# A change to a kernel

A Trainium2 kernel in raw Bass. Each change is traced through the code before it is run; then its result is given, and at the end why.

## The inputs

From the reference program:

~~~python
D_MODEL = 1024
BATCH = 1
SEQ = 512
DEPTH = 2
N_MIXERS = 2
CONV_CHANNELS = D_MODEL
CONV_WIDTH = 31
HEAD_DIM = 64
HEADS_PER_GROUP = 4
DILATION_PAIRS = ((128, 1), (512, 4), (2048, 16))
N_GROUPS = len(DILATION_PAIRS)
N_HEADS = N_GROUPS * HEADS_PER_GROUP
D_ATTN = N_HEADS * HEAD_DIM
N_BUCKETS = 32
REL_MAX_DISTANCE = 2048
D_FF = -(-8 * D_MODEL // (3 * 256)) * 256
EPS = 1e-6
N_CONV_LAYERS = (DEPTH + 1) // 2
N_ATTN_LAYERS = DEPTH // 2
NEG_INF = -1e30
DEPTH_2 = 1
RET_HEADS = 8
DSA_HEADS = 8
RET_WIDTH = RET_HEADS * HEAD_DIM
DSA_WIDTH = DSA_HEADS * HEAD_DIM
MIX_WIDTH = RET_WIDTH + DSA_WIDTH
IDX_HEADS = 8
IDX_DIM = 64
TOPK_MAX = 256
RET_CHUNK = 128
Q_BLOCK = 128
D_FF_2 = 2816
CONV_WIDTH_2 = 3
ROPE_THETA = 10000.0
IN_SIZES = (RET_WIDTH, RET_WIDTH, RET_WIDTH, RET_WIDTH,
            DSA_WIDTH, HEAD_DIM, HEAD_DIM,
            IDX_HEADS * IDX_DIM, IDX_DIM, IDX_HEADS)
_drawn_inputs = setup_inputs
def setup_inputs(seed=0):
    out = dict(first_inputs(seed))
    for name, value in second_inputs(seed + 1).items():
        if name != "x":
            out[name + "_2"] = value
    return out
def setup_inputs(seed=0):
    import zlib
    import numpy as np
    out = dict(_drawn_inputs(seed))
    spreads = {}
    factors = {'conv_b_pw1': 2.685,
     'conv_ln_b': 3.103,
     'mix_norm_post_2': 3.507,
     'ffn_norm_pre_2': 3.483,
     'ffn_norm_post_2': 5.084,
     'conv_b_2': 7.058}
    for name, (base, spread) in spreads.items():
        noise = np.random.default_rng([zlib.crc32(name.encode()), seed]).standard_normal(out[name].shape)
        drawn = base * np.exp(spread * noise) if base else spread * noise
        out[name] = __import__('jax').numpy.asarray(drawn.astype(out[name].dtype))
    for name, factor in factors.items():
        out[name] = (out[name] * factor).astype(out[name].dtype)
    return out
~~~

## The kernel

This version passes the check below. Parts that the changes do not touch are left out, as marked.

~~~python
import concourse.bass as bass
from concourse import mybir
from concourse.alu_op_type import AluOpType as ALU
from contextlib import ExitStack
F32 = mybir.dt.float32
F32R = mybir.dt.float32r
ACT = mybir.ActivationFunctionType
AX = mybir.AxisListType
P = 128
SEQ = 512
D_MODEL = 1024
DT = D_MODEL // P
# ... lines 13 to 87 left out
INP_KINDS = ["kv", "iq", "iq", "aq", "aq", "rk", "rq", "rv", "rk", "rq", "rv", "rg", "rg"]
INP_BANKS = [(2, 3), (0, 1), (6, 7)] + [(0, 1)] * 9 + [(0, 3)]
# ... lines 90 to 103 left out
class Layer:
    def __init__(self, name, n, kt, base):
        self.name, self.n, self.kt, self.base = name, n, kt, base
# ... lines 107 to 109 left out
    def v(self, mult=1, add=0):
# ... lines 111 to 134 left out
def build(nc, a, out):
    layers, base = {}, 0
    for name, n, kt in LAYERS:
        layers[name] = Layer(name, n, kt, base)
        base += n
    units = base
    order = [layers[x[0]] for x in LAYERS]
    kts = [l.kt for l in order for _ in range(l.n)]
# ... lines 143 to 147 left out
    with ctx:
# ... lines 149 to 166 left out
        cmat = sb("cmat", [P, 9, P])
# ... lines 168 to 250 left out
        PS = [ctx.enter_context(nc.psum_tensor(f"PS{i}", [P, SEQ], F32)) for i in range(8)]
        AUX = PS[4:8]
# ... lines 253 to 257 left out
        ident, ones, swap, dup, dupswap, headsum = (cmat[:, i, :] for i in range(6))
        sel = [cmat[0:GROUP_HEADS, 6 + i, :] for i in range(2)]
        later = cmat[:, 8, :]
# ... lines 261 to 287 left out
        const2_in = sem("const2_in")
# ... lines 289 to 297 left out
        acc_free = sem("acc_free")
        x_ready = sem("x_ready")
# ... lines 300 to 368 left out
        f_applied = sem("f_applied")
# ... lines 370 to 436 left out
        def _(sp):
            def load(L, src, j):
                u = j.plus(L.base)
# ... lines 440 to 495 left out
                        if j - 4 in ROPE_UNITS:
                            swap_halves(j - 4)
                        if j == 10:
                            decay(0)
                            decay(1)
                        load(L, a["inp"], At(j))
                    swap_halves(9)
                    continue
                if L.name == "wout":
                    for j in range(L.n):
                        if j == 1:
                            decay(2)
                            decay(3)
                        load(L, a["wout"], At(j))
                    continue
                steps(sp, L.n, lambda j: load(L, a[L.name], j))
            for m in (0, 2, 6, 4):
                if m >= DT - POOL_LAST:
                    sp.wait_ge(x_pool, m - DT + POOL_LAST + 1)
                else:
                    sp.wait_ge(x_ready, 48 + m + 1)
                sp.dma_start(out[:, m, :], X[:, m, :]).then_inc(out_done[0], 16)
            for i in range(2):
                sp.wait_ge(out_done[i], 16 * (DT // 2))
        @block.tensor
        def _(pe):
            def after(made, base):
                return lambda k: (made, base + k + 1)
            def product(b, kt, half, k, x_hi, x_lo, bank=None, first=0, last=None):
                dst = PS[2 * b + half if bank is None else bank]
                last = kt - 1 if last is None else last
                c = k * COLS + half * P
                wh, wl = W_hi[b][:, c:c + P], W_lo[b][:, c:c + P]
                nc.tensor.matmul(dst[:], wh, x_hi[:, k, :], start=(k == first), stop=False)
                nc.tensor.matmul(dst[:], wh, x_lo[:, k, :], start=False, stop=False)
                return nc.tensor.matmul(dst[:], wl, x_hi[:, k, :], start=False, stop=(k == last))
            def products(b, kt, half, x_hi, x_lo, between=None):
                for k in range(kt):
                    last = product(b, kt, half, k, x_hi, x_lo)
                    if between is not None and k % 2 and k < kt - 1:
                        between()
                last.then_inc(acc_ready, 1)
                if between is not None:
                    between()
            def both_halves(b, kt, x_hi, x_lo, ready):
                for k in range(kt):
                    pe.wait_ge(*ready(k))
                    for half in range(2):
                        last = product(b, kt, half, k, x_hi, x_lo)
                        if k == kt - 1:
                            last.then_inc(acc_ready, 1)
            def unit(L, j, x_hi, x_lo, ready=None, between=None, beside_second=None):
                u = j.plus(L.base)
                pe.wait_ge(w_lo, u.v(1, 1))
                if u.i is not None or u.c >= 2:
                    pe.wait_ge(acc_free, u.v(1, -1))
                if ready is not None:
                    both_halves(u.parity, L.kt, x_hi, x_lo, ready)
                    return
                products(u.parity, L.kt, 0, x_hi, x_lo, between)
                products(u.parity, L.kt, 1, x_hi, x_lo, between or beside_second)
            def rms_sum(n):
                if n:
                    pe.wait_ge(std_made, n)
                pe.wait_ge(ss_made, SS_BASE[n] + SS_ADDS[n])
                nc.tensor.matmul(AUX[0][:], ones, SSUM[:], start=True, stop=True).then_inc(stat_ready, 1)
            def token_sum(n):
                pe.wait_ge(std_made, n)
                for part in range(3):
                    if part == 0:
                        pe.wait_ge(ss_made, SS_BASE[n] + SS_ADDS[n])
                    else:
                        pe.wait_ge(sq_made, 8 * n + 6 + part)
                    src = (SSUM, SQ[:, 0, :], SQ[:, 1, :])[part]
                    for b in range(4):
                        last = nc.tensor.matmul(AUX[0][:, b:b + 1], tokens(src, b), ones[:, 0:1],
                                                start=(part == 0 and b == 0), stop=(part == 2 and b == 3))
                last.then_inc(stat_ready, 1)
            def first_sum():
                pe.wait_ge(ss_made, SS_ADDS[MIX0])
# ... lines 576 to 581 stand in the diff
                last.then_inc(made, 1)
            def linear(name, x_hi=H_hi, x_lo=H_lo, ready=None, norm=None, beside_last=None):
                L = layers[name]
                def step(j):
                    first = j.i is None and j.c == 0
                    last = j.i is None and j.c == L.n - 1
                    unit(L, j, x_hi, x_lo, ready if first else None, None, beside_last if last else None)
                    if first and norm is not None:
                        rms_sum(norm)
                steps(pe, L.n, step, first=1)
            pe.wait_ge(const_in, 16)
            def bias_products():
                pe.wait_ge(tab_in, 32)
                pe.wait_ge(pads_set, 2)
                pe.wait_ge(const2_in, 16)
                pe.wait_ge(acc_free, layers["pw2"].base)
                for g in range(3):
                    nc.tensor.matmul(PS[1 + g][0:GROUP_HEADS, 0:DIAG], table[:, GROUP_HEADS * g:GROUP_HEADS * (g + 1)],
                                     onehot[:, g, :], start=True, stop=True).then_inc(fvec_ps, 1)
            def conv_tap(n):
                m, t = PE_TAPS[n]
                p = [x for x, _ in PE_TILES].index(m)
                c, x = n // CHUNK, n % CHUNK
                if n == 0:
                    pe.wait_ge(std_made, 1)
                if n in (0, *PE_ENDS):
                    pe.wait_ge(u_lo, p + 1)
                    pe.wait_ge(r_copied, COPIED_NORMS.index(MIX0) + 1)
                    if p == 2:
                        pe.wait_ge(conv_pe_taken, 1)
                if x == 0:
                    pe.wait_ge(diag_made, c + 1)
                d_hi, d_lo = D_hi[c % 3][:, x, :], D_lo[c % 3][:, x, :]
                x_hi, x_lo = UP_hi[:, p % 2, t:t + SEQ], UP_lo[:, p % 2, t:t + SEQ]
                nc.tensor.matmul(AUX[p % 2][:], d_hi, x_hi, start=n in (0, *PE_ENDS), stop=False)
                nc.tensor.matmul(AUX[p % 2][:], d_hi, x_lo, start=False, stop=False)
                nc.tensor.matmul(AUX[p % 2][:], d_lo, x_hi, start=False, stop=t == CONV_WIDTH - 1).then_inc(conv_pe, 1)
            L = layers["pw1"]
            for k in range(L.kt):
                if k == 0:
                    pe.wait_ge(first_lo, 1)
                if k == DT // 2:
                    pe.wait_ge(w_lo, 1)
                pe.wait_ge(h_lo_made, k + 1)
                for half in range(2):
                    last = product(0, L.kt, half, k, H_hi, H_lo)
                    if k == L.kt - 1:
                        last.then_inc(acc_ready, 1)
            for j in range(1, L.n):
                pe.wait_ge(w_lo, j + 1)
                if j >= 2:
                    pe.wait_ge(acc_free, j - 1)
                for half in range(2):
                    for k in range(L.kt):
                        last = product(j % 2, L.kt, half, k, H_hi, H_lo)
                        if k == L.kt - 1:
                            last.then_inc(acc_ready, 1)
                        g = SLOTS * j + 8 * half + k
                        if g == SUM0_AT:
                            first_sum()
                        if g == SPREAD0_AT:
                            pe.wait_ge(r_made, MIX0 + 1)
                            token_spread(AUX[1], r_ps)
                        if g >= FIRST_TAP and g % 2 == 0:
                            conv_tap((g - FIRST_TAP) // 2)
            for n in range(TAPS_INSIDE, len(PE_TAPS)):
                conv_tap(n)
                if n == 55:
                    bias_products()
            pe.wait_ge(acc_free, L.n)
            pe.wait_ge(ln_sum, len(MEAN_POOL) - 1)
            nc.tensor.matmul(PS[0][:], ones, SSUM[:], start=True, stop=False)
            pe.wait_ge(conv_made, MADE.index(5) + 1)
            nc.tensor.matmul(PS[0][:], ones, CV[:, 5, :], start=False, stop=False)
            pe.wait_ge(conv_made, MADE.index(6) + 1)
            nc.tensor.matmul(PS[0][:], ones, CV[:, 6, :], start=False, stop=False)
            pe.wait_ge(conv_made, MADE.index(7) + 1)
            nc.tensor.matmul(PS[0][:], ones, CV[:, 7, :], start=False, stop=True).then_inc(ln_sum_ready, 1)
            pe.wait_ge(fvec_made, 3)
            for n, m in enumerate(LN_SUMS):
                if m == LN_PAIR:
                    pe.wait_ge(xc_made, DT + 1)
# ... lines 664 to 669 stand in the diff
                pe.wait_ge(acc_free, L.base)
                for k in range(L.kt + 1):
                    if k < L.kt:
                        pe.wait_ge(h_lo_made, H_BASE[FFN_PRE] + k + 1)
                        for half in range(2):
                            last = product(L.base % 2, L.kt, half, k, H_hi, H_lo)
                            if k == L.kt - 1:
                                last.then_inc(acc_ready, 1)
                    if k:
                        last = product(1 - L.base % 2, L.kt, 0, k - 1, H_hi, H_lo)
                        if k == L.kt:
                            last.then_inc(acc_ready, 1)
                for k in range(L.kt):
                    last = product(1 - L.base % 2, L.kt, 1, k, H_hi, H_lo)
                    if k == L.kt - 1:
                        last.then_inc(acc_ready, 1)
                    if k == 3:
                        pe.wait_ge(ss_made, SS_BASE[FFN_PRE] + SS_ADDS[FFN_PRE])
                        pe.wait_ge(std_made, FFN_PRE)
                        for b in range(4):
                            tok = nc.tensor.matmul(AUX[0][:, b:b + 1], tokens(SSUM, b), ones[:, 0:1], start=(b == 0), stop=(b == 3))
                        tok.then_inc(stat_ready, 1)
                pe.wait_ge(w_lo, L.base + 3)
                for half in range(2):
                    for k in range(L.kt):
                        last = product(L.base % 2, L.kt, half, k, H_hi, H_lo, 6 + half)
                        if k == L.kt - 1:
                            last.then_inc(acc_ready, 1)
                        if half == 0 and k == 2:
                            pe.wait_ge(r_made, FFN_PRE + 1)
                            token_spread(AUX[1], r_ps)
            def feed_forward(l, norm):
                if norm == FFN_PRE:
                    L = layers[f"gu{l}a"]
                    three_units(L)
                    steps(pe, L.n, lambda j: None if j.i is None and j.c < 3 else unit(L, j, H_hi, H_lo), first=3)
                else:
                    linear(f"gu{l}a", ready=after(h_lo_made, H_BASE[norm]), norm=norm)
                linear(f"dn{l}a", HID_hi, HID_lo, ready=after(hid_lo_made, gu_base[f"gu{l}a"]))
                linear(f"gu{l}b")
                linear(f"dn{l}b", HID_hi, HID_lo, ready=after(hid_lo_made, gu_base[f"gu{l}b"]))
            feed_forward(0, FFN0)
            L = layers["qkv"]
            S_BANK, T_BANK, PV_BANK, ROW_BANK = PS[2:4], PS[4:6], PS[6], PS[7]
            def evicted(kind, t):
                return 2 * QKV_UNITS.index((kind, t // 2)) + t % 2 + 1
            def value_transposes(t):
                pe.wait_ge(qkv_made, evicted("v", t))
                if t in (2, 4):
                    pe.wait_ge(row_made, t // 2)
                elif t:
                    pe.wait_ge(v_tok, t)
                for b in range(4):
                    last = nc.tensor.transpose(ROW_BANK[:, b * P:(b + 1) * P], tokens(VQK[:, t, :], b), ident)
                last.then_inc(v_t, 1)
            def dilated_scores(n):
                t, blks = JOBS[n]
                pe.wait_ge(qkv_made, evicted("k", t | 1))
                if n:
                    pe.wait_ge(l_made, 2 * n)
                for blk, c, w, keys in blks:
                    for i in range(2):
                        lo = HD * i
                        k = VQK[lo:lo + HD, 12 + t, :]
                        k = k[:, P * keys[0]:P * (keys[-1] + 1)] if t < 2 else tokens(k, blk)
                        last = nc.tensor.matmul(S_BANK[i][:, c:c + w], tokens(VQK[lo:lo + HD, 6 + t, :], blk), k,
                                                start=True, stop=True)
                        if blk == blks[-1][0]:
                            last.then_inc(s_made, 1)
            def chunks(n):
                return [(blk, c + P * i, key) for blk, c, w, keys in JOBS[n][1] for i, key in enumerate(keys)]
            def dilated_transposes(n):
                if n == 0:
                    pe.wait_ge(std_made, MIX1 + 1)
                for i in range(2):
                    pe.wait_ge(e_made, 2 * n + i + 1)
                    if n:
                        pe.wait_ge(pt_made, 2 * n + i - 1)
                    for x, (blk, c, key) in enumerate(chunks(n)):
                        last = nc.tensor.transpose(T_BANK[i][:, x * P:(x + 1) * P], LE[:, 2 * (n % 2) + i, c:c + P], ident)
# ... lines 750 to 773 left out
            def spread(t):
# ... lines 775 to 779 left out
                for b in range(4):
                    for i in range(2):
                        h = 4 * b + 2 * (t % 2) + i
                        last = nc.tensor.matmul(T_BANK[t % 2][HD * i:HD * (i + 1), b * P:(b + 1) * P],
                                                RW[:, t // 2, h:h + 1].to_broadcast([P, HD]), ident, start=True, stop=True)
# ... lines 785 to 800 left out
            for j in range(1, L.n):
                u = L.base + j
                pe.wait_ge(w_lo, u + 1)
                if j == 1:
                    pe.wait_ge(acc_free, u - 1)
# ... lines 806 to 814 left out
            pe.wait_ge(w_lo, L.base + 1)
            pe.wait_ge(l_made, 16)
            for k in range(L.kt):
# ... lines 818 to 825 left out
                for half in range(2):
                    last = product(L.base % 2, L.kt, half, k, HID_hi, HID_lo)
# ... lines 828 to 833 left out
            def kv_transposes():
                pe.wait_ge(std_made, FINAL + 1)
                for i in range(2):
                    pe.wait_ge(inp_taken, i + 1)
                    for b in range(4):
                        last = nc.tensor.transpose(AUX[i][:, b * P:(b + 1) * P], A2[i][:, b * P:(b + 1) * P], ident)
                    last.then_inc(kv_tr, 1)
            def index_scores(p):
# ... lines 842 to 848 left out
                for i in range(2):
                    lo, w = HD * i, P * (b + 1)
                    nc.tensor.matmul(AUX[(2 * p + i) % 4][:, 0:w], IQ[lo:lo + HD, t, b * P:(b + 1) * P],
# ... lines 852 to 854 left out
                w = P * (b + 1)
                if n == 0:
                    pe.wait_ge(idx_rel, 24)
                else:
                    pe.wait_ge(a_e, 2 * n)
                if b == 0:
                    pe.wait_ge(rope_made, 5 + t)
                for i in range(2):
                    nc.tensor.matmul(S_BANK[i][:, 0:w], AQ[HD * i:HD * (i + 1), t, b * P:(b + 1) * P],
                                     KK[HD * i:HD * (i + 1), 0:w], start=True, stop=True).then_inc(a_s, 1)
            def dsa_transposes(n, i):
                b, t = DSA_JOBS[n]
                pe.wait_ge(a_p, 2 * n + i + 1)
                if i:
                    pe.wait_ge(a_pt, 2 * n + 1)
                elif n:
                    pe.wait_ge(oa_made, n)
                for c in range(b + 1):
                    last = nc.tensor.transpose(TO_BANK[:, c * P:(c + 1) * P], E2[:, i, c * P:(c + 1) * P], ident)
                last.then_inc(a_pt_ps, 1)
            def dsa_values(n):
                b, t = DSA_JOBS[n]
                pe.wait_ge(a_pt, 2 * n + 2)
                for c in range(b + 1):
                    for i in range(2):
                        last = nc.tensor.matmul(TO_BANK[HD * i:HD * (i + 1), 0:P], AV[:, c, :],
                                                PT2[:, i, c * P:(c + 1) * P], start=(c == 0), stop=(c == b))
                last.then_inc(a_o, 1)
            def rv_transposes(n):
                pe.wait_ge(inp_taken, 2 * (7 if n < 2 else 10) + n % 2 + 1)
                if n >= 2:
                    pe.wait_ge(rd_made, 16)
                src = T4[(2 if n < 2 else 0) + n % 2]
                for b in range(4):
                    last = nc.tensor.transpose(RS_BANK[n % 2][:, b * P:(b + 1) * P], src[:, b * P:(b + 1) * P], ident)
                last.then_inc(rv_ps, 1)
            def ret_scores(n):
                t, mb = RET_JOBS[n]
                if n % 4 == 0:
                    pe.wait_ge(rv_tok, 2 if t < 2 else 4)
                    pe.wait_ge(rope_made, (11, 12, 15, 16)[t])
                if n:
                    pe.wait_ge(rd_made, 2 * n)
                for i in range(2):
                    lo = HD * i
                    nc.tensor.matmul(RS_BANK[i][:, 0:SEQ - P * mb], RQK[lo:lo + HD, 4 + t, P * mb:P * (mb + 1)],
                                     RQK[lo:lo + HD, t, P * mb:SEQ], start=True, stop=True).then_inc(rs_ps, 1)
            def ret_values(n):
                t, mb = RET_JOBS[n]
                pe.wait_ge(rd_made, 2 * n + 2)
                if mb == 0 and t:
                    pe.wait_ge(rstd, t)
                for i in range(2):
                    lo, c = HD * i, HD * (2 * t + i)
                    last = nc.tensor.matmul(RO_BANK[lo:lo + HD, P * mb:SEQ], RVT[:, mb, c:c + HD],
                                            A2[i][:, 0:SEQ - P * mb], start=(mb == 0), stop=(mb == 3))
                last.then_inc(ro_ps, 1)
            def head_sum(t):
                pe.wait_ge(r_sq, t + 1)
                pe.wait_ge(r_out, t + 1)
                nc.tensor.matmul(RO_BANK[:], headsum, SSUM[:], start=True, stop=True).then_inc(rsum_ps, 1)
            def beside(g):
                if g == STAT_AT:
                    pe.wait_ge(ssum2, 8)
                    nc.tensor.matmul(AUX[1][:], ones, SSUM2[:], start=True, stop=True).then_inc(stat2_ready, 1)
                    rms_sum(FINAL)
                if g == KV_AT:
                    kv_transposes()
                if g in INDEX_AT:
                    index_scores(INDEX_AT.index(g))
                if g in RV_AT:
                    rv_transposes(RV_AT.index(g))
                if g in HEADSUM_AT:
                    head_sum(HEADSUM_AT.index(g))
                if g in RET_LAST_AT:
                    ret_values(4 * RET_LAST_AT.index(g) + 3)
                if g in RET_AT:
                    n = RET_AT.index(g)
                    if n % 4:
                        ret_values(n - 1)
# ... lines 935 to 940 stand in the diff
                if r == 2 and 1 <= q <= 16:
                    dsa_transposes(q - 1, 1)
                if r == 4 and 1 <= q <= 16:
                    dsa_values(q - 1)
            unit(L, At(0), H_hi, H_lo, after(h_lo_made, H_BASE[FINAL]))
            for j in range(1, L.n):
                u = L.base + j
                pe.wait_ge(w_lo, u + 1)
                if j == 1:
                    pe.wait_ge(acc_free, u - 1)
                for half in range(2):
                    if j == 3:
                        pe.wait_ge(inp_taken, 2 + half + 1)
                    if j >= 4:
                        pe.wait_ge(inp_taken, 2 * (j - 1) + half + 1)
                    if (j, half) == (12, 1):
                        pe.wait_ge(a_e, 32)
                    for k in range(L.kt):
                        last = product(u % 2, L.kt, half, k, H_hi, H_lo, INP_BANKS[j][half])
                        if k == L.kt - 1:
                            last.then_inc(acc_ready, 1)
                        beside(SLOTS * j + 8 * half + k)
            L = layers["wout"]
            pe.wait_ge(w_lo, L.base + 1)
            pe.wait_ge(inp_taken, 25)
            for k in (4, 5, 6, 7, 0, 1, 2, 3):
                if k < 4:
                    pe.wait_ge(m_lo_made, k + 1)
                else:
                    pe.wait_ge(a_lo_made, k - 3)
                for half in range(2):
                    last = product(L.base % 2, L.kt, half, k, H_hi, H_lo, first=4, last=3)
# ... lines 973 to 981 stand in the diff
            token_spread(AUX[1], r_ps)
            token_spread(AUX[2], r_ps)
        def split_hi(act, L, j):
            u = j.plus(L.base + 2)
            if u.i is None and u.c >= units:
                return
            kt = L.kt if u.i is not None else kts[u.c]
            hi_of(act, u, kt)
        def hi_of(act, u, kt):
            b = u.parity
            n = kt * COLS
            act.wait_ge(raw_in[b], u.half(16, 16))
            if u.i is not None or u.c >= 2:
                act.wait_ge(acc_ready, u.v(2, -2))
            nc.scalar.activation(W_hi[b][:, 0:n], W_raw[b][:, 0:n], ACT.Copy).then_inc(w_hi, 1)
        @block.scalar
        def _(act):
            act.dma_start(cmat[:, 0:2, :], a["cmat"][:, 0:2, :]).then_inc(const_in, 16)
            act.wait_ge(gain_in, 16)
            act.wait_ge(eps_set, 2)
            warms = [0]
            def warm_table(function):
                if warms[0]:
                    act.wait_ge(warmed, warms[0])
                nc.scalar.activation(warm[:, 0:1], epst[:], function).then_inc(warmed, 1)
                warms[0] += 1
            def h_hi(n, gain, m):
                if n:
                    act.wait_ge(x_ready, m.v(1, X_BASE[n] + 1))
                if n == FFN0 and m.i is None and m.c == 0:
                    act.wait_ge(rows_out, 16)
                dst = H_hi[:, bass.ds(m.v(), 1), :].rearrange("p o n -> p (o n)")
                src = X[:, bass.ds(m.v(), 1), :].rearrange("p o n -> p (o n)")
                scale = vec(gain, m) if gain is not None else FG[:, bass.ds(m.v(), 1)]
                nc.scalar.activation(dst, src, ACT.Copy, scale=scale).then_inc(h_hi_made, 1)
            def square(n, m, src=None):
                if src is None:
                    src = X[:, bass.ds(m.v(), 1), :].rearrange("p o n -> p (o n)")
                first = m.i is None and m.c == 0
                i = m.v(1, SS_BASE[n] - 2) if m.i is not None or m.c >= 2 else SS_BASE[n]
                if i if isinstance(i, int) else True:
                    act.wait_ge(ss_made, i)
                if first and n:
                    act.wait_ge(stat_ready, n)
                if first and n == FFN0:
                    act.wait_ge(ln_sum_ready, 1)
                dst = SSUM[:] if first else SQ[:, m.parity, :]
                nc.scalar.activation(dst, src, ACT.Square).then_inc(sq_made, 1)
                if n == FINAL:
                    dst = SSUM2[:] if first else SQ2[:, m.parity, :]
                    if m.i is not None or m.c >= 3:
                        act.wait_ge(ssum2, m.v(1, -2))
                    nc.scalar.activation(dst, src, ACT.Square, scale=vec("final", m)).then_inc(ssum2_sq, 1)
            def token_std(n):
                act.wait_ge(stat_ready, n + 1)
                nc.scalar.activation(STD4[:], AUX[0][:, 0:4], ACT.Sqrt, bias=epst[:], scale=1.0 / D_MODEL).then_inc(std_made, 1)
            def std(n):
                act.wait_ge(stat_ready, n + 1)
                nc.scalar.activation(STD[:], AUX[0][:], ACT.Sqrt, bias=epst[:], scale=1.0 / D_MODEL).then_inc(std_made, 1)
            def first_square(m):
                nc.scalar.activation(FIRST_SQ[m], X[:, m, :], ACT.Square).then_inc(sq_made, 1)
            warm_table(ACT.Sqrt)
            act.wait_ge(first_in, 16)
            nc.scalar.activation(W_hi[0][:, 0:FIRST_COLS], W_raw[0][:, 0:FIRST_COLS], ACT.Copy).then_inc(w_half, 1)
            for m in range(0, DT, 2):
                if m == 2:
                    act.wait_ge(raw_in[0], 16)
                    nc.scalar.activation(W_hi[0][:, FIRST_COLS:2 * FIRST_COLS], W_raw[0][:, FIRST_COLS:2 * FIRST_COLS],
                                         ACT.Copy).then_inc(w_hi, 1)
                act.wait_ge(x_in[m // 2], 16)
                h_hi(MIX0, "norm_mix0", At(m))
                h_hi(MIX0, "norm_mix0", At(m + 1))
                if m >= 2:
                    first_square(m - 2)
                    first_square(m - 1)
            hi_of(act, At(1), kts[1])
            first_square(DT - 2)
            first_square(DT - 1)
            act.wait_ge(vec_in, 16)
            act.dma_start(cmat[:, 2:9, :], a["cmat"][:, 2:9, :]).then_inc(const2_in, 16)
# ... lines 1062 to 1064 left out
            def take_conv():
                act.wait_ge(conv_pe, PE_ENDS[0])
                m = PE_TILES[0][0]
                nc.scalar.activation(CV[:, m, :], AUX[0][:], ACT.Identity, bias=vec("b_dw", m)).then_inc(conv_pe_taken, 1)
# ... lines 1069 to 1084 left out
            def diagonals(c):
# ... lines 1086 to 1089 left out
                for x, (m, t) in enumerate(PE_TAPS[CHUNK * c:CHUNK * (c + 1)]):
                    for dst, tap in ((D_hi, tap_hi), (D_lo, tap_lo)):
                        w = tap[:, t * DT + m:t * DT + m + 1].bitcast(F32)
                        last = nc.scalar.activation(dst[c % 3][:, x, :], ident, ACT.Copy, scale=w)
# ... lines 1094 to 1097 left out
            def beside_pw1(g):
                j, s = divmod(g, SLOTS)
                if s == 0:
                    if j == 1:
# ... lines 1102 to 1104 left out
                        nc.scalar.activation(R[:], AUX[1][:], ACT.Copy).then_inc(r_copied, 1)
# ... lines 1106 to 1177 left out
            def last_hi(part):
                u = At(layers["wout"].base + layers["wout"].n + 1)
# ... lines 1180 to 1227 left out
            def keys_first(n):
                w = P * sum(len(keys) for _, _, _, keys in JOBS[n][1])
# ... lines 1230 to 1271 left out
            def raw_copy(j, half):
                i = RAW_UNITS.index(j)
                act.wait_ge(acc_ready, 2 * (L.base + j) + half + 1)
# ... lines 1275 to 1284 left out
            def index_relu(p):
# ... lines 1286 to 1288 left out
                for n in (2 * p, 2 * p + 1):
# ... lines 1290 to 1295 left out
                    nc.scalar.activation(buf[n % 4], AUX[n % 4][:, 0:w], ACT.Relu).then_inc(idx_rel, 1)
# ... lines 1297 to 1344 left out
            def beside(g):
                if g == STAT_AT:
                    act.wait_ge(stat2_ready, 1)
                    nc.scalar.activation(STD[:], AUX[1][:], ACT.Sqrt, bias=eps2t[:], scale=1.0 / D_MODEL).then_inc(std2_made, 1)
                    act.wait_ge(stat_ready, FINAL + 1)
                    nc.scalar.activation(RF[:], AUX[0][:], ACT.Sqrt, bias=epst[:], scale=1.0 / D_MODEL).then_inc(std_made, 1)
# ... lines 1351 to 1385 left out
            def mixed_hi(k):
# ... lines 1387 to 1389 left out
                else:
                    act.wait_ge(acc_ready, 2 * (L.base + L.n))
# ... lines 1392 to 1406 left out
            def conv_gate_steps(name, j0, norm=None):
                L, q0 = layers[name], gu_base[name]
                def step(j):
                    if norm is None or j.i is not None or j.c != 1:
                        split_hi(act, L, j)
                    if j.i is None and j.c == 0 and norm is not None:
# ... lines 1413 to 1415 left out
                        nc.scalar.activation(R[:], AUX[1][:], ACT.Copy).then_inc(r_copied, 1)
# ... lines 1417 to 1434 left out
            nc.scalar.activation(R[:], AUX[2][:], ACT.Copy).then_inc(r_copied, 1)
# ... lines 1436 to 1442 left out
        def _(pool):
# ... lines 1444 to 1492 left out
            pool.wait_ge(acc_ready, 2 * (L.base + L.n))
# ... lines 1494 to 1556 left out
        def _(dve):
# ... lines 1558 to 1570 left out
            def split_lo(L, j):
                u = j.plus(L.base + 2)
# ... lines 1573 to 1608 left out
            def conv(count, upto):
                while count and todo and todo[0][0] < upto:
                    m, t = todo.pop(0)
                    acc = AUX[2 + t % 2][:]
# ... lines 1613 to 1626 left out
                    if t == CONV_WIDTH - 1:
                        dve.wait_ge(conv_step, taken_steps[0])
                        nc.vector.tensor_tensor(CV[:, m, :], CV[:, m, :], AUX[3][:], ALU.add).then_inc(conv_made, 1)
                        dve.wait_ge(conv_made, MADE.index(m) + 1)
            def conv_join(p):
# ... lines 1632 to 1634 left out
                nc.vector.tensor_tensor(CV[:, m, :], CV[:, m, :], AUX[p % 2][:], ALU.add).then_inc(conv_made, 1)
# ... lines 1636 to 1647 left out
            for j in range(L.n):
                u = At(L.base + j)
# ... lines 1650 to 1660 left out
                nc.vector.tensor_tensor(T_u[:], PS[2 * b][:], R[:], ALU.mult).then_inc(acc_free, 1)
                dve.wait_ge(gate_act, j + 1)
                dve.wait_ge(acc_free, j + 1)
# ... lines 1664 to 1702 left out
            def add_steps(name, x0, norm=None, gain=None, bias=None):
                L = layers[name]
                def step(j):
                    u = j.plus(L.base)
# ... lines 1707 to 1721 left out
                    nc.vector.sem_inc(acc_free, 1)
# ... lines 1723 to 1727 left out
            def gate_steps(name, norm=None):
                L, q0 = layers[name], gu_base[name]
                def step(j):
                    u = j.plus(L.base)
# ... lines 1732 to 1737 left out
                    nc.vector.tensor_tensor(T_u[:], PS[2 * b + 1][:], R[:], ALU.mult).then_inc(acc_free, 1)
                    dve.wait_ge(acc_free, u.v(1, 1))
# ... lines 1740 to 1758 left out
            def taken_qkv(j, half):
                kind, g = QKV_UNITS[j]
                m = QKV_TILES[kind] + 2 * g + half
                dve.wait_ge(acc_ready, 2 * (L.base + j) + half + 1)
                nc.vector.tensor_tensor(permuted(VQK[:, m, :], g), by_step(PS[QKV_BANKS[j] + half][:], g),
                                        by_step(R[:], g), ALU.mult).then_inc(qkv_made, 1)
                if half:
                    dve.wait_ge(qkv_made, 2 * j + 2)
                    nc.vector.sem_inc(acc_free, 1)
# ... lines 1768 to 1801 left out
            def take_pair(t):
                dve.wait_ge(pv_done, 1 + max(n for n, (x, _) in enumerate(JOBS) if x == t))
# ... lines 1804 to 1890 left out
            def taken(j, half):
                dve.wait_ge(acc_ready, 2 * (L.base + j) + half + 1)
                kind, bank = INP_KINDS[j], PS[INP_BANKS[j][half]]
# ... lines 1894 to 1906 left out
                if kind == "aq":
                    i = nc.vector.scalar_tensor_tensor(out=dst, in0=bank[:], scalar=-HD ** -0.5, in1=scale, op0=ALU.mult, op1=ALU.mult)
                else:
                    i = nc.vector.tensor_tensor(dst, bank[:], scale[:] if scale is R else scale, ALU.mult)
                i.then_inc(inp_taken, 1)
                if half:
                    dve.wait_ge(inp_taken, 2 * j + 2)
                    nc.vector.sem_inc(acc_free, 1)
# ... lines 1915 to 1934 left out
            def kv_tokens():
                dve.wait_ge(kv_tr, 1)
                nc.vector.tensor_copy(AV[:], AUX[0][:].rearrange("p (b n) -> p b n", b=4)[:, :, HD:2 * HD]).then_inc(av_made, 1)
                dve.wait_ge(kv_tr, 2)
                nc.vector.tensor_scalar(IW[:], AUX[1][:].rearrange("p (b n) -> p b n", b=4)[:, :, HD:HD + 8],
# ... lines 1940 to 2050 left out
            def y_steps(name, y0, add):
                L = layers[name]
                def step(j):
                    u = j.plus(L.base)
# ... lines 2055 to 2068 left out
                    nc.vector.sem_inc(acc_free, 1)
# ... lines 2070 to 2083 left out
            def last_lo(part):
                u = At(layers["wout"].base + layers["wout"].n + 1)
# ... lines 2086 to 2092 left out
            def add_normed(n, gain, k, tiles, split):
# ... lines 2094 to 2104 left out
                for m in range(tiles):
                    if m >= 2 or k:
                        dve.wait_ge(x_ready, 40 + 8 * k + m - 1 if m >= 2 else 48)
                    t = AUX[2 + m % 2] if split else PS[2 + m % 2]
                    nc.vector.scalar_tensor_tensor(out=t[:], in0=Y[:, m, :], scalar=vec(gain, m), in1=AUX[1][:],
# ... lines 2110 to 2117 left out
            def conv_gate_steps(name, j0, norm=None):
                L, q0 = layers[name], gu_base[name]
                q = q0 - 44
                def step(j):
                    u = j.plus(L.base)
                    b = u.parity
                    first = j.i is None and j.c == 0 and norm is not None
                    bank = 6 if j.i is None and j.c == 2 and norm is not None else 2 * b
# ... lines 2126 to 2132 left out
                    for i in range(2):
                        dve.wait_ge(acc_ready, u.v(2, 1 + i))
                        nc.vector.tensor_tensor(GP[:, i, 2:SEQ + 2], PS[bank + i][:], R[:], ALU.mult).then_inc(g3_in, 1)
                    dve.wait_ge(g3_in, j.v(2, 2 * q + 2))
                    nc.vector.sem_inc(acc_free, 1)
# ... lines 2138 to 2153 left out
def constants(np):
    f = np.float32
    cmat = np.zeros((P, 9, P), f)
    p = np.arange(P)
    cmat[p, 0, p] = 1
    cmat[:, 1] = 1
    cmat[(p // HD) * HD + (p + HD // 2) % HD, 2, p] = 1
    cmat[p % HD, 3, p] = 1
    cmat[(p + HD // 2) % HD, 4, p] = 1
    cmat[:, 5] = p[:, None] // HD == p[None, :] // HD
    for i in range(2):
        cmat[2 * i + p // HD, 6 + i, p] = 1
    cmat[:, 8] = p[None, :] > p[:, None]
# ... lines 2167 to 2190 left out
    return {"to_tokens": to_tokens, "masks": masks.reshape(P, 8), "cmat": cmat, "onehot": onehot, "rotary": rotary.astype(f), "decay": np.ascontiguousarray(decay.transpose(1, 0, 2)).astype(f)}
def kernel(**inputs):
# ... lines 2193 to 2241 left out
    arrays["vecs"] = np.concatenate([tiles(parts[n]) for n, _ in VECS if n in parts] + [arrays.pop("masks")], 1)
# ... lines 2243 to 2251 left out
~~~

## The check

Each version is built for the chip and then run in the instruction-level simulator with its race detector on. The run must end, and the outputs must be finite and agree with the reference within bounds. A version can fail by a data race, a semaphore race, a deadlock, NaN or inf, wrong values, a read of memory that it has not written, or a refusal by the build. The simulator fills memory that was never written with NaN and refuses most reads of bytes that still belong to an earlier tile.

## Change 1, to the kernel above

~~~diff
--- before.py
+++ after.py
@@ -576,6 +576,9 @@
                 for b in range(4):
                     last = nc.tensor.matmul(AUX[0][:, b:b + 1], tokens(SSUM, b), ones[:, 0:1], start=(b == 0), stop=(b == 3))
                 last.then_inc(stat_ready, 1)
+            def idle_products(bank, n):
+                for _ in range(n):
+                    nc.tensor.matmul(bank[:], ident, cmat[:, 0:4, :].rearrange("p a b -> p (a b)"), start=True, stop=True)
             def token_spread(bank, made):
                 for b in range(4):
                     last = nc.tensor.matmul(tokens(bank, b), R4[:, b:b + 1].to_broadcast([P, P]), ident, start=True, stop=True)
@@ -664,6 +667,8 @@
                 else:
                     pe.wait_ge(xc_sq, m + 1)
                 nc.tensor.matmul(PS[1][:], ones, LN_SQ[m % 4], start=(n == 0), stop=(n == len(LN_SUMS) - 1)).then_inc(ln_var_ready, 1)
+            pe.wait_ge(const2_in, 16)
+            idle_products(PS[2], 7)
             linear("pw2", HID_hi, HID_lo, ready=after(ln_lo_made, 0))
             def three_units(L):
                 pe.wait_ge(w_lo, L.base + 2)
@@ -935,6 +940,8 @@
                     ret_scores(n)
                 q, r = divmod(g - DSA_AT, DSA_STRIDE)
                 if r == 0 and 1 <= q <= 16:
+                    if q == 1:
+                        idle_products(PS[6], 4)
                     dsa_transposes(q - 1, 0)
                 if r == 1 and 0 <= q < 16:
                     dsa_scores(q)
@@ -973,9 +980,11 @@
                     if k == 3:
                         last.then_inc(acc_ready, 1)
             steps(pe, L.n, lambda j: None if j.i is None and j.c == 0 else unit(L, j, H_hi, H_lo), first=1)
+            idle_products(AUX[2], 1)
             token_sum(MIX_POST)
             pe.wait_ge(r_made, MIX_POST + 1)
             token_spread(AUX[1], r_ps)
+            idle_products(AUX[2], 3)
             feed_forward(2, FFN_PRE)
             token_sum(FFN_POST)
             pe.wait_ge(r_made, FFN_POST + 1)
~~~

### Trace

1. Hunks in order.
 - Hunk 1 defines `idle_products(bank, n)`: n matmuls into a whole bank, stationary `ident`, moving `cmat[:, 0:4, :]` as 512 columns, start and stop both True.
 - Hunk 2 waits `const2_in >= 16`, then 7 products into PS[2], before `linear("pw2")`.
 - Hunk 3: 4 products into PS[6] in the inp loop's `beside`, at q == 1, r == 0, before `dsa_transposes(0, 0)`.
 - Hunk 4: 1 product into AUX[2] = PS[6] after the wout steps and before `token_sum(MIX_POST)`; 3 more after `token_spread(AUX[1], r_ps)`, before `feed_forward(2, FFN_PRE)`.

2. Operands. `cmat` is [P, 9, P]; slices 0 to 3 are contiguous, so the rearrange gives [128, 512], one fp32 bank of output. Contraction is 128 on both sides. `ident` is `cmat[:, 0, :]`, the same dtype. Legal for TensorE.

3. Are cmat 0:4 written? `cmat[:, 0:2, :]` arrives under `const_in`, on which pe waits 16. `cmat[:, 2:9, :]` arrives under `const2_in`; hunk 2 waits 16, and `bias_products` waited earlier on the same queue. Later calls follow in pe order. The operands are written.

4. Hunk 2, PS[2]. Who used it last? pw1 units with odd parity use PS[2], PS[3]; `pe.wait_ge(acc_free, L.n)` precedes the LN sums, so the pw1 evictions are over, provided acc_free marks both halves. In pw1 the increment rides on `PS[2 * b]` times R, with `dve.wait_ge(gate_act, j + 1)` after it; PS[2b] is the even half, so for PS[2] the increment is on its own reader.
 `bias_products` writes PS[1 + g][0:4] for g = 0..2, hence PS[1], PS[2] and PS[3]. Their readers are closed by `pe.wait_ge(fvec_made, 3)` before the LN_SUMS loop, if fvec_made counts the three copies; its maker is left out, but the passing code already writes PS[1] after that wait and three products fit three counts.
 Does an LN reader use PS[2]? The sums use PS[0] and PS[1]. pw2's first unit has parity base % 2; whichever banks it takes, it writes with start=True on the same engine, and pe writes land in order.

5. The next reader of PS[2] waits on acc_ready of a later product, which follows the idle products in program order. No semaphore is incremented, so no count shifts. Could a DVE scratch write use PS[2] here? `add_normed` with split False uses `PS[2 + m % 2]`, but it belongs to a norm at the end (k and x_ready 40 + 8k), not between the LN and pw2. Not an overlap from the printed lines.

6. Hunk 3, PS[6]. `INP_BANKS` gives (6, 7) to unit 2 only; the others use (0, 1) and the last (0, 3). AUX[2] = PS[6] also serves `index_scores`: `AUX[(2 * p + i) % 4]`, read by ACT `index_relu`, counted by idx_rel. TO_BANK, RS_BANK and RO_BANK are defined in left-out lines. S_BANK is PS[2:4]. RS_BANK needs two banks and RO_BANK one; from banks 4 to 7, TO_BANK is the fourth. Is PS[6] TO_BANK? Placing the call immediately before `dsa_transposes(0, 0)` fits that, but the line is not printed.

7. Is PS[6] free at q == 1? `dsa_scores(0)` at q == 0, r == 1 waits `idx_rel >= 24` on pe, earlier in order. Each p covers n = 2p and 2p+1 with several banks; 24 counts look like the whole of the index reads, 12 pairs. So ACT reads of AUX[2] are complete before q == 1. Unit 2's bank PS[6] was taken, since j == 3 waits `inp_taken` 2 + half + 1, 3 and 4 for unit 1, and j >= 4 waits 2(j-1)+1 >= 7 at j = 4, covering unit 2 (5, 6).
 If PS[6] were RO_BANK with a retention job open, that job's open accumulation would be cleared. `ret_values(n - 1)` accumulates in RO_BANK across mb 0..3. The two RS banks may pair as AUX[0:2], that is PS[4:6], paralleling `T_BANK = PS[4:6], PV_BANK = PS[6], ROW_BANK = PS[7]`. RO_BANK and TO_BANK would then take 6 and 7 in an unknown order. If TO is PS[6], `dsa_transposes(0, 0)` itself writes there with only `a_p` waited at n = 0, and the pe products are covered by idx_rel.

8. Hunk 4, first call. At wout's end, PS[6] was last a bank of TO_BANK, RS_BANK or RO_BANK. The readers of these banks feed the attention and retention outputs; wout's opening waits `m_lo_made` and `a_lo_made`, products of those outputs. Units of wout use 2b + half, banks 0 to 3. Closed.

9. Second call, after `token_spread(AUX[1])`. `add_normed` with split True writes `AUX[2 + m % 2]` with `scalar_tensor_tensor`, with `in1=AUX[1][:]`: DVE scratch in PS[6]. Which norm splits? MIX_POST is followed by FFN_PRE, whose H tiles must be made, while the FFN_POST end has `token_spread(AUX[2], r_ps)` beside AUX[1].

10. The spread of AUX[1] increments r_ps, and DVE then starts `add_normed(MIX_POST)`, writing AUX[2] at m = 0. The three idle products come after the increment, with no wait between. If split is True there, PE writes PS[6] while DVE writes and reads it.
 Alternative: split False uses PS[2], PS[3], but `three_units` puts L.base % 2 and the other parity into banks 0 to 3 while h_lo_made tiles still arrive; PS[2] scratch would collide with those products. At FFN_POST no such unit follows, so PS[2] is free and AUX[2] holds the second spread, which AUX[2] scratch would destroy. So split is True at MIX_POST.

11. Ranking. The unordered pair on PS[6] after hunk 4's spread is the fault: three PE writes against a DVE write released by the spread. Forecast: a race, a PSUM bank conflict included; hunk 3's bank is a secondary doubt.

Verdict before the run: it fails with a data race (chance of passing: 10 in 100).

### Result

The version failed with a data race.

~~~text
PsumBankConflict: PSUM bank conflict (core 0): DVE WRITE(PS6) and the earlier PE WRITE(PS6) both use PSUM bank 6, partitions 0-31, and nothing orders them: the earlier instruction is PE instruction #5948 and engine DVE is only synchronized with PE instructions through #5945.
Prior Instruction I-5857 :  PE Matmult out=[dt.float32@PS6_set:[[512, 128], [1, 512]]] in=[dt.float32@cmat_58_set:[[1152, 128], [1, 512]], dt.float32@cmat_58_set:[[1152, 128], [1, 128]]] start_tensor_calc=True stop_tensor_calc=True tile_size=(128, 128) tile_position=(0, 0) 
Current Instruction I-11608 : DVE TensorScalarPtr wait:S[x_ready]>=40 out=[dt.float32@PS6_set:[[512, 128], [1, 512]]] in=[dt.float32@Y_104_set:[[4096, 128], [1, 512]], dt.float32@vecs_59_set+344:[[552, 128], [1, 1]], dt.float32@PS5_set:[[512, 128], [1, 512]]] op0=AluOpType.mult reverse0=False op1=AluOpType.mult reverse1=False apply_transpose=False is_tensor_scalar_addr=False is_scalar_tensor_tensor=True is_tensor_tensor_scan=False negate_second_output=False  update:S[f_applied]++1
~~~

## Trying a fix

Step 10 found it: PE #5948 is the last of the three products into PS6, while DVE is ordered only through #5945, the end of the spread. The repair needs a bank outside `add_normed`'s scratch; AUX[0] is free once `token_std` has read it.

~~~diff
--- before.py
+++ after.py
@@ -985,5 +985,6 @@
             pe.wait_ge(r_made, MIX_POST + 1)
             token_spread(AUX[1], r_ps)
-            idle_products(AUX[2], 3)
+            pe.wait_ge(std_made, MIX_POST + 1)
+            idle_products(AUX[0], 3)
             feed_forward(2, FFN_PRE)
             token_sum(FFN_POST)
~~~

The three products keep their place but leave the scratch banks AUX[2] and AUX[3]. The wait orders them after ACT's read of AUX[0] for MIX_POST, and the next printed writer, the FFN_PRE token sum, runs on the same queue with its own start. The wait cannot block, since `token_std` waits only for the token sum, which PE has issued before it, and no count changes. What remains is a left-out use of PS4, or a later fault that this stop hid; both look unlikely. Chance of passing: 92 in 100.

The patched version passed the check.

The run confirms that PS[4] can take the three products at that place; the patched version was not run on a chip. The patch cures the fault and gives up nothing of the change. The added wait is likely redundant, as `r_made` probably follows that reading. That #5945 ends the spread is a count back from #5948, not printed. That no left-out line uses PS[4] there was a guess, which the run supports. The single product left in PS[6] was not tested alone.

## Why change 1 failed

A semaphore increment on a compute instruction, such as the spread's last matmul, covers the compute that its engine issued before it. The spread's increment released DVE, and products issued later in the PE queue are outside what DVE waited for. Before the change no PE write to PS[6] stood between the spread and `three_units`, whose products into bank 6 come only after waits on all the `h_lo_made` tiles of that norm.

A chip could be harmed: the PSUM page of the Trainium skill says that two engines in one bank and quadrant at once raise `PSUM_COLLISION` and that colliding writes are mostly dropped.

The trace in hindsight. The trace's forecast was right, and steps 9 and 10 decided it. The result confirms split at this norm, which step 10 inferred since the call is left out. Steps 6 and 7 guessed TO_BANK, RS_BANK and RO_BANK from left-out lines; the patched version keeps `idle_products(PS[6], 4)` and passes, so that doubt is settled for the simulator. Hunk 2 also stays. Step 8 closed the earlier single product on unseen readers; it stays in PS[6] in the patched version, which passes. Step 7's reading of `idx_rel` 24 as all index reads also rests on unseen lines. Step 6 is false in one detail: `INP_BANKS` gives (2, 3) to unit 0, so not all the units besides 2 and the last use (0, 1); nothing about PS[6] depends on it.

To carry over. When filler matmuls are added after the instruction whose increment releases another engine, check whether that engine's next work uses the filler's PSUM bank, because the semaphore already passed does not cover what was issued after it.
